# A change to a kernel

A Trainium2 kernel in Tile. Each change is traced through the code before it is run; then its result is given, and at the end why.

## The inputs

From the reference program:

~~~python
D_MODEL = 1024
BATCH = 1
SEQ = 1024
DEPTH = 1
DEC_BATCH = 1
DEC_SEQ = 64
PAST_LEN = 512
CHUNK = 64
D_MIX = D_MODEL
D_SSM = D_MIX // 2
D_POOL = D_MIX - D_SSM
SSM_HEAD_DIM = 64
SSM_HEADS = D_SSM // SSM_HEAD_DIM
SSM_GROUPS = 2
SSM_HPG = SSM_HEADS // SSM_GROUPS
D_STATE = 128
CONV_W = 4
CONV_DIM = D_SSM + 2 * SSM_GROUPS * D_STATE
SSD_BLOCK = CHUNK
POOL_WINDOWS = (2, 4, 8, 16)
N_POOL_GROUPS = len(POOL_WINDOWS)
POOL_GROUP = D_POOL // N_POOL_GROUPS
POOL_HIST = max(POOL_WINDOWS) - 1
D_FF = ((8 * D_MODEL + 2) // 3 + 255) // 256 * 256
D_PLE = 256
IN_COLS = D_SSM + CONV_DIM + SSM_HEADS + D_POOL
EPS = 1e-6
kernel_name = "ssd_pool_hybrid_stream_step"
~~~

The reference program's inputs, by name, type and shape:

~~~text
x_prompt: float32 [1, 1024, 1024]
x_sample: float32 [1, 64, 1024]
state_ssm: float32 [1, 1, 8, 64, 128]
state_conv: float32 [1, 1, 3, 1024]
state_pool: float32 [1, 1, 15, 512]
p_prompt: float32 [1, 1, 1024, 256]
p_sample: float32 [1, 1, 64, 256]
pre_mix_g: float32 [1, 1024]
w_in: float32 [1, 1024, 2056]
conv_w: float32 [1, 4, 1024]
conv_b: float32 [1, 1024]
dt_bias: float32 [1, 8]
a_log: float32 [1, 8]
d_skip: float32 [1, 8]
ssm_norm_g: float32 [1, 512]
pool_w: float32 [1, 4, 128, 128]
pool_b: float32 [1, 4, 128]
pool_scale: float32 [1, 512]
w_out: float32 [1, 1024, 1024]
post_mix_g: float32 [1, 1024]
pre_ffn_g: float32 [1, 1024]
w_gate: float32 [1, 1024, 2816]
w_up: float32 [1, 1024, 2816]
w_down: float32 [1, 2816, 1024]
post_ffn_g: float32 [1, 1024]
w_ple_gate: float32 [1, 1024, 1024]
w_ple_proj: float32 [1, 256, 1024]
ple_norm_g: float32 [1, 1024]
~~~

## The kernel

This version passes the check below. Parts that the changes do not touch are left out, as marked.

~~~python
from contextlib import ExitStack
import concourse.bass as bass
import concourse.tile as tile
from concourse import mybir
from concourse._compat import with_exitstack
F32 = mybir.dt.float32
F32R = mybir.dt.float32r
I32 = mybir.dt.int32
AF = mybir.ActivationFunctionType
ALU = mybir.AluOpType
PSUM = bass.MemoryType.PSUM
P = 128
SEQ = 1024
DEC = 64
T = SEQ + DEC
CH = ((0, 272), (272, 272), (544, 272), (816, 272))
CW = 272
NC = len(CH)
LAST = NC - 1
ORD_X = (0, 1, 2, 3)
ORD_Z = (0, 1, 2, 3)
ORD_F = (0, 1, 2, 3)
ORD_E = (0, 1, 2, 3)
NB_SSD = (3, 5, 7, 9)
POL = (3, 2, 1, 0)
SEQ_IN = '4567pppp'
NZ = 3
XM, XF, XP = 'GGGD', 'GDGD', 'GDDD'
XE = ('AD', 'AD', 'AD', 'AD')
# ... lines 30 to 35 stand in the diff
P_W = 2
P_SSD = 0
P_GATE = 3
P_MIX = 2
P_XP = 3
P_CONV = 3
P_SQ = 1
P_SQM = 0
P_XS = 3
P_SQH = 0
P_DT = 3
P_DTE = 1
# ... lines 48 to 54 stand in the diff
X_LATE = 18
NK = 8
EPS = 1e-6
HIST = 15
CONVW = SEQ + 3 + DEC
EXTW = HIST + SEQ + HIST + DEC
NFF = 22
NSSD = 9
_PCOLS = {}
# ... lines 64 to 76 left out
def chunk_parts(c):
    t0, n = CH[c]
    if c < LAST:
        return ((0, n, 0, t0),)
    return ((0, n - DEC, 0, t0), (n - DEC, DEC, 1, 0))
class Sem:
    def __init__(self, n):
        self.free = n
    def ok(self):
        return self.free > 0
    def take(self):
        assert self.free > 0
        self.free -= 1
    def give(self):
        self.free += 1
class Banks:
    def __init__(self):
        self.order = list(range(8))
        self.pairs = False
        self.held = {}
    @property
    def free(self):
        return len(self.order)
    def ok(self):
        return bool(self.order)
    def ok2(self):
        return any(b ^ 1 in self.order for b in self.order)
    def take(self):
        b = self.order[0]
        if self.pairs:
            b = next((x for x in self.order if x ^ 1 not in self.order), b)
        self.order.remove(b)
        return b
    def take2(self):
        b = min((b for b in (0, 2, 4, 6) if b in self.order and b + 1 in self.order),
                key=lambda b: max(self.order.index(b), self.order.index(b + 1)))
# ... lines 113 to 116 left out
        self.held[id(ap)] = ap, bs
        return ap
    def give(self, ap):
        self.order.extend(self.held.pop(id(ap))[1])
class Slots:
    def __init__(self):
        self.small, self.page, self.held = [], [], {}
    def free(self, page=False):
        return len(self.page) + (0 if page else len(self.small))
    def take(self, name, dtype, page=False):
        q = self.page if page or not self.small else self.small
        slot = q.pop(0)
        pool, tag, width = slot
        t = pool.tile([P, width], dtype, tag=tag, name=name)
        if width > 4 * CW:
            t = t[:, :4 * CW]
        self.held[id(t)] = t, q, slot
        return t
    def give(self, t):
        _, q, slot = self.held.pop(id(t))
        q.append(slot)
class Act:
    def __init__(self, slots, name):
        self.slots = slots
        self.raw = [[slots.take(f"{name}_{s}{h}", F32R, True) for h in range(2)] for s in range(2)]
        self.pages = [[t.rearrange("p (k t) -> p k t", k=4) for t in ts] for ts in self.raw]
    def v(self, s, k, n=None):
        return self.pages[s][k // 4][:, k % 4, :n]
    def give(self):
        for ts in self.raw:
            for t in ts:
                self.slots.give(t)
class Wt:
    def __init__(self, hi, lo, give=None):
        self.t = hi, lo
        self.give = give
    def v(self, s, k):
        return self.t[s][:, k, :]
class At(float):
    pass
class Layout:
    PIECE = 0.92
    def __init__(self):
        self.now = T0
        self.seq = 0
        self.jobs = []
        self.busy = {"A": BA, "D": BD, "G": 0.0}
        self.port = {"E": 0.0, "G": 0.0}
        self.done = 0.0
        self.mem = 0.0
        self.rate = RATE
        self.fill = []
        self.filling = False
    def spawn(self, gen, prio=5):
        self.seq += 1
        job = {"gen": gen, "prio": (prio, self.seq), "t": max(self.now, self.done), "eng": "P", "req": None, "ready": 0.0}
        if self.step(job):
            self.jobs.append(job)
            self.jobs.sort(key=lambda j: j["prio"])
    def step(self, job):
# ... lines 177 to 184 left out
        if not callable(req):
            wait = req[2] if len(req) > 2 else 0
            eng = "D" if req[0] == "E" else req[0]
            job["ready"] = max(job["t"] + (HOP if eng != job["eng"] else HOPS), wait) if isinstance(wait, At) else job["t"] + (0.04 if wait == TW else wait * self.PIECE if wait >= 3 else HOP if eng != job["eng"] else HOPS)
# ... lines 189 to 192 left out
    def tick(self, length=None):
        self.now += (length or self.PIECE / 2)
        far = self.now + AHEAD
        while True:
# ... lines 197 to 231 left out
            start, job = best
# ... lines 233 to 241 left out
    def until(self, cond, what=""):
        n = 0
        while not cond():
            if self.fill and not self.filling and self.fill[0][0]():
                self.filler()
                continue
            self.tick()
            n += 1
            assert n < 500, what
# ... lines 251 to 254 left out
    def drain(self):
        self.until(lambda: not self.jobs, "drain")
@with_exitstack
def trunk(ctx, tc, xT, par, wmix, wdt, poolw, wout, wff, wdn, wpg, wpp, pT, ssm0,
          yT, ssm_o, conv_o, pool_o, h1_d, pool_d, e_d, af_d, ac_d):
    nc = tc.nc
    ve, ac, gp, pe, sy = nc.vector, nc.scalar, nc.gpsimd, nc.tensor, nc.sync
# ... lines 262 to 264 left out
    actp = ctx.enter_context(tc.tile_pool(name="actp", bufs=1))
    slots = Slots()
# ... lines 267 to 275 left out
    lay = Layout()
    spawn, tick, until = lay.spawn, lay.tick, lay.until
    banks = Banks()
# ... lines 279 to 289 left out
    def bankn(q, name):
        if q.n == 2:
            return bank2(name)
        until(banks.ok, name)
        b = banks.take()
        return banks.hold(psall[:, b:b + 1, :CW], b)
# ... lines 296 to 300 left out
    def dma(dst, src, cols):
        sy.dma_start(dst, src)
        return lay.load(cols)
    def dma_add(dst, src, cols):
        gp.dma_start(dst, src, accum_op=ALU.add)
# ... lines 306 to 317 left out
    def sub(eng, lo, src, hi):
        eng.tensor_tensor(lo, src, hi.bitcast(F32), ALU.subtract)
    wsem = Sem(2)
    W = {}
# ... lines 322 to 327 left out
    def wjob(name, src, tag, bufs, ready=None, width=2 * NK * P, raw=None, at=None, free=None, start=None, keep=lambda: 0):
        k = tag_n[tag] = tag_n.get(tag, -1) + 1
        tag_done.setdefault(tag, 0)
        def gen():
# ... lines 332 to 334 left out
            if raw is None:
                yield lambda: wsem.ok() and slots.free() > keep()
                wsem.take()
                rt, raw = small(f"raw_{name}")
                yield ("S", 0, 0)
                at = dma(raw, src, NK * P)
                def free():
                    slots.give(rt)
                    wsem.give()
# ... lines 344 to 372 left out
    def mmt(n):
        return (1.0625 * n + 12) / 2400
    PASSES = ((0, 0), (0, 1), (1, 0))
# ... lines 376 to 382 left out
    def mm3(w, act, L, ks=range(NK)):
        return [(w.v(wi, k), act.v(xi, k, L)) for wi, xi in PASSES for k in ks]
    def run_k(pairs, act, L, have, what):
        left, first = list(range(NK)), True
        while left:
# ... lines 388 to 393 left out
            first = False
            tick(3 * len(pairs) * mmt(L))
    def rstd_job(accs, L, D, name, got, fast=False, rest=None, free=nts.give):
# ... lines 397 to 445 left out
    class Halves:
        def __init__(self, pages):
            self.left, self.halves, self.of, self.stay = pages, [], {}, True
        def ok(self):
            return bool(self.halves) or self.left > 0 and slots.free(True) > 0
        def take(self, name):
            if not self.halves:
                t = slots.take(name, F32, True)
                self.left -= 1
                two = [t[:, 2 * CW * h:2 * CW * h + 2 * CW].rearrange("p (c t) -> p c t", c=2) for h in range(2)]
                for v in two:
                    self.of[id(v)] = t, two
                self.halves.extend(two)
            return self.halves.pop(0)
        def give(self, v):
            self.halves.append(v)
            if not self.stay:
                self.drop()
# ... lines 464 to 471 left out
    n2 = Halves(NN2)
    class SumSq:
        def __init__(self, name, n, then, prio):
            self.name, self.n, self.then, self.prio = name, n, then, prio
            self.acc, self.begun, self.done = None, False, 0
        def add(self, src, used=None):
            spawn(self.job(src, used), self.prio)
        def job(self, src, used):
            first, self.begun = not self.begun, True
            yield lambda: (first or self.acc is not None) and n2.ok()
            sq = n2.take(f"sq_{self.name}")
            yield ("A", 0.65, 1)
            ac.activation(sq, src, AF.Square)
            if used:
                used()
            if first:
                self.acc = sq
            else:
                yield ("E", 0.72)
                ve.tensor_tensor(self.acc, self.acc, sq, ALU.add)
                n2.give(sq)
            self.count()
# ... lines 494 to 503 left out
        def free(self):
            n2.give(self.acc)
    pha = ExitStack()
    keep = pha.enter_context(tc.tile_pool(name="keep", bufs=1, reuse_waits="tile"))
    extp = ctx.enter_context(tc.tile_pool(name="extp", bufs=1, side="right", reuse_waits="tile"))
    class Exts:
        def __init__(self, n):
            self.order, self.held = [f"ext{i}" for i in range(n)], {}
        def ok(self):
            return bool(self.order)
        def give(self, t):
            self.order.append(self.held.pop(id(t))[1])
# ... lines 516 to 521 left out
    erp = early.enter_context(tc.tile_pool(name="erp", bufs=6, side="right", reuse_waits="tile"))
# ... lines 523 to 535 left out
        exts.held[id(t)] = t, tag
# ... lines 537 to 540 left out
    xsem = Sem(6)
# ... lines 542 to 544 left out
    def x_dma(c, k2):
        L = CH[c][1]
        xsem.take()
        raw = erp.tile([P, 2, CW], F32, tag="xr", name=f"xraw{c}_{k2}")
# ... lines 549 to 562 left out
    def dt_evac(ps, c):
        t0, L = CH[c]
# ... lines 565 to 580 left out
        for _, _, used in pair:
# ... lines 582 to 588 left out
        ac.activation(X[c].v(0, k, L), rv, AF.Identity, scale=pcol("pre_mix_g", k))
# ... lines 590 to 612 left out
            (ve if add_e == "D" else gp).tensor_tensor(x_acc[c][:, :L], x_acc[c][:, :L], sq[:, :L], ALU.add)
# ... lines 614 to 618 left out
    def x_rstd(c, acc, fast=False):
        t0, L = CH[c]
# ... lines 621 to 633 left out
    for _ in range(NWARM):
# ... lines 635 to 650 left out
    early_raw[1] = (raw1, dma(raw1, wmix[1], NK * P), lambda: (slots.give(rt1), wsem.give()))
# ... lines 652 to 660 left out
    for i in [1, 2, 3] + MID + [12, 13, 14, 15]:
        r, at, free = early_raw.get(i, (None, None, None))
# ... lines 663 to 691 left out
    def x_job():
        for k2 in range(2):
            x_spawn(ORD_X[1], k2, *xr1[k2], P_XP)
        for c in ORD_X[1:]:
            for k2 in range(2 if c == ORD_X[1] else 0, 4):
                yield xsem.ok
# ... lines 698 to 700 left out
    def proj_evac(ps, c, dst, off_prompt, off_sample, after=None, pre=None):
# ... lines 702 to 725 left out
    def conv_post(i):
        pre = PRE[i]
        dst = xs[:, i] if i < 4 else (bt[:, i - 4] if i < 6 else ct[:, i - 6])
        yield ("A", 1.25, 1)
        ac.activation(dst, pre[:, 0:CONVW], AF.Identity, bias=pcol("conv_b", i), scale=pcol("conv_w", i))
        for w_ in range(1, 4):
# ... lines 732 to 767 left out
    NH = 8 * NSSD
    def ct_(name):
        return keep.tile([P, NH], F32, name=name)
# ... lines 771 to 773 left out
    def pw_job():
        for g in range(2):
            src = pwr[g][:, :2 * P].rearrange("p (g d) -> p g d", g=2)
# ... lines 777 to 783 left out
    def dt_chain():
# ... lines 785 to 794 left out
        s1, s2, s3, s1w = s1w[:, :NH], s2[:, :NH], s3[:, :NH], s1w[:, NH:NH + P]
# ... lines 796 to 807 left out
        ac.activation(s1, s1, AF.Exp, scale=-1.0)
# ... lines 809 to 832 left out
        ve.scalar_tensor_tensor(dta.rearrange(by_c, h=8), dt.rearrange(by_c, h=8), -1.0,
                                ea[:, :8].unsqueeze(1).broadcast_to([P, NSSD, 8]), ALU.mult, ALU.mult)
        for _ in range(2):
# ... lines 836 to 848 left out
        at = dma(ac_d, s1w[:NH], 1)
# ... lines 850 to 864 left out
    def decay(c):
# ... lines 866 to 868 left out
        at = dma(e, ac_d[8 * c:8 * c + 8].partition_broadcast(P), 2 * P)
# ... lines 870 to 876 left out
    def ssd(c):
        sample, first = c == 8, c == 0
        L = DEC if sample else P
        t0 = SEQ + 3 if sample else P * c
# ... lines 881 to 1032 left out
        for c, (t0, L) in enumerate(CH):
# ... lines 1034 to 1082 left out
    zsem = Sem(NZ)
    def z_job(i, c, ps, zz):
        t0, L = CH[c]
        yield zsem.ok
# ... lines 1087 to 1094 left out
        for s, n, v in parts_view(i, c):
            yield ("E", 0.12 + n * 0.00125, 1)
            ve.tensor_tensor(v, v, z[:, s:s + n], ALU.mult)
        zsem.give()
        zz.append(i)
    def gate(c, zz):
        t0, L = CH[c]
        accs = []
        for g in range(2):
# ... lines 1104 to 1110 left out
            yield ("E", 0.45)
            ve.tensor_tensor(acc[:, :L], acc[:, :L], sq[:, :L], ALU.add)
            nts.give()
            accs.append(acc)
        got = []
        yield from rstd_job(accs, L, 256.0, f"g_{c}", got, fast=True, free=lambda: (nts.give(), nts.give()))
        yield lambda: M[c] is not None
# ... lines 1118 to 1125 left out
    def mix_split(c, i):
        for s, n, v in parts_view(i, c):
            yield ("A", 0.12 + n * 0.0012, 1)
            ac.copy(M[c].v(0, i)[:, s:s + n], v)
        for s, n, v in parts_view(i, c):
            yield ("E", 0.12 + n * 0.00125)
            sub(ve, M[c].v(1, i)[:, s:s + n], v, M[c].v(0, i)[:, s:s + n])
        mix_done[c, i] = 1
    def pool_mix(c, i):
        L = CH[c][1]
        yield lambda: ((c, i) in spilled or i in pool_n) and nts.ok()
# ... lines 1137 to 1139 left out
        yield ("S", 0, 3)
        yield from pool_split(c, i, p_, dma(p_[:, :L], pool_d[c][:, i], L))
    def pool_split(c, i, p_, wait=1):
        L = CH[c][1]
        yield ("A", 0.4, wait)
        ac.copy(M[c].v(0, 4 + i, L), p_[:, :L])
        yield ("G", 0.91)
        sub(gp, M[c].v(1, 4 + i, L), p_[:, :L], M[c].v(0, 4 + i, L))
        nts.give()
        mix_done[c, 4 + i] = 1
    for m in range(NK):
        spawn(wjob(f"out_{m}", wout[m], "w" if m < 3 else "pg", 3, start=(lambda: bool(opened)) if m > 4 else None), 3)
    for c in ORD_Z:
# ... lines 1153 to 1162 left out
        M[c] = Act(slots, f"mix{c}")
        for i in range(4):
            spawn(pool_mix(c, i), 2 if c == ORD_Z[0] else 4)
        spawn(gate(c, zz), P_GATE)
    NP = NFF // 2
    FORMS = ("B11", "B21", "T2", "T1", "T3", "T4", "B22")
    MW = {1: ("A11", "B11"), 2: ("A12", "B21"), 3: ("S4", "B22"), 4: ("A22", "T4"),
          5: ("S1", "T1"), 6: ("S2", "T2"), 7: ("S3", "T3")}
# ... lines 1171 to 1178 stand in the diff
        L = CH[c][1]
        flag = []
        used = [0]
        scaled = [0, 0]
        ss2 = SumSq(f"h{c}", 4, lambda: spawn(second(), 0), P_SQH)
        def two(i):
            if XM[i] != "A":
                yield n2.ok
                xr = n2.take(f"xr{c}_{i}")
                yield ("S", 0, 0)
                at = dma(xr, xT[c][:, 2 * i:2 * i + 2], 2 * L)
# ... lines 1190 to 1196 left out
            if XM[i] == "A":
                yield ("S", 0, 0)
                yield ("S", 0, dma_add(v, xT[c][:, 2 * i:2 * i + 2], 2 * L))
            elif XM[i] == "G":
                yield ("G", 1.35, at)
                gp.tensor_tensor(v, v, xr, ALU.add)
            else:
                yield ("E", 0.73, at)
                ve.tensor_tensor(v, v, xr, ALU.add)
            if XM[i] != "A":
                n2.give(xr)
            at = dma(h1_d[c][:, 2 * i:2 * i + 2], v, 2 * L)
            ss2.add(v, lambda: spawn(scale(i, v, at), P_SCL))
        def scale(i, v, at):
            for q in range(2):
                yield ("A", 0.48, at)
# ... lines 1213 to 1232 left out
    def hforms(p):
        raw = {(kh, th): mfp[2 * p + th][kh] for kh in range(2) for th in range(2)}
        b = {key: tiles4(t) for key, t in raw.items()}
        lo = set()
        def form(f, src):
            yield lambda: slots.free(True) >= 2
            ts = [slots.take(f"h{p}_{f}_{s}", F32R, True) for s in range(2)]
            h_need[0] -= 2
            vs = [tiles4(t) for t in ts]
            yield ("A", 1.0, 1)
            ac.copy(vs[0], src)
            def low():
                yield ("E", 1.29)
                sub(ve, vs[1], src, vs[0])
                lo.add(f)
                HF[p][f] = vs, ts
            spawn(low(), 0)
        def add(dst, x, y):
            yield ("E", 1.29)
            ve.tensor_tensor(dst, x, y, ALU.subtract)
        yield lambda: (2 * p, 0) in normed
        yield from form("B11", b[0, 0])
        yield lambda: (2 * p, 1) in normed
        yield from form("B21", b[1, 0])
        yield lambda: (2 * p + 1, 0) in normed and "B11" in lo
        yield from add(b[0, 0], b[0, 1], b[0, 0])
        yield from form("T1", b[0, 0])
        yield lambda: (2 * p + 1, 1) in normed and "T1" in lo
        yield from add(b[0, 0], b[1, 1], b[0, 0])
# ... lines 1262 to 1276 stand in the diff
            ac.activation(mf[:, i % 2 * 2 + q, :], d[:, q, :], AF.Identity, scale=pcol("post_mix_g", 2 * i + q))
        ss.add(d, lambda: banks.give(d))
    class Unit:
        def __init__(self, name, ks, srcs, ready, b, used, keep=False):
# ... lines 1281 to 1287 stand in the diff
            yield lambda: ((not n or late) and rsem.free >= 2
                           and not (n and units[n - 1].keep and not u.keep and len(all_forms) < 7 * n)
                           and slots.free() >= 2 + (h_need[0] if n and not slots.small else 0))
            rsem.take()
            rsem.take()
            ts = [slots.take(f"raw_{u.name}_{h}", F32) for h in range(2)]
            yield ("S", 0, 0)
            vs, at = [], None
            for t, (src, shape) in zip(ts, u.srcs):
                v = t[:, :2 * u.ks * P]
                at = dma(v.rearrange("p (a b n) -> p a b n", b=shape[1], n=P) if len(shape) > 1 else
                         v.rearrange("p (a n) -> p a n", n=P), src, 2 * u.ks * P)
                if len(shape) > 1:
                    v = v.rearrange("p (k h n) -> p h k n", h=2, n=P)
                else:
                    v = v.rearrange("p (h k n) -> p h k n", h=2, n=P)
                vs.append(v)
            u.at = at
            u.a = {"A11": vs[0][:, 0], "A12": vs[0][:, 1], "A21": vs[1][:, 0], "A22": vs[1][:, 1]}
# ... lines 1307 to 1318 stand in the diff
                u.room = [(t, t[:, w * i:w * i + w], left) for i in range(n)]
            t, v, left = u.room.pop(0)
            v = v.rearrange("p (s k n) -> p s k n", s=2, n=P)
            yield ("A", 0.1 + 0.13 * u.ks, u.at)
            ac.copy(v[:, 0], src)
            def give():
# ... lines 1325 to 1347 stand in the diff
        prev = None
        for u in units:
            yield lambda: u.r is not None
# ... lines 1351 to 1357 stand in the diff
            yield from add(u, "A21", "A11", "A21", ALU.subtract)
# ... lines 1359 to 1366 stand in the diff
    class Pass:
        def __init__(self, u, on, ps=(0, 1), last=True, **kw):
            self.u, self.on, self.ps, self.last = u, on, ps, last
# ... lines 1370 to 1375 stand in the diff
        wf, bf = MW[m]
        until(lambda: wf in u.wf, f"{u.name} {wf}")
        until(lambda: all(u.ready(bf, p) for p in q.ps), f"{u.name} {bf}")
        w = u.wf[wf]
        for k in range(u.ks):
            for wi, xi in PASSES:
                for p in q.ps:
                    pe.matmul(d[:, p - q.ps[0], :], w.v(wi, k), u.b(bf, xi, p, k), start=start and not k and not wi and not xi,
                              stop=k == u.ks - 1 and wi == 1, skip_group_check=True)
            tick(3 * q.n * mmt(CW))
        if q.last:
            u.wf.pop(wf).give()
        for p in q.ps:
            u.used(bf, p)
        q.on(q, m)
    A_DONE = {}
    def evac(q, m):
        tA, tD = (0.65, 0.73) if q.n == 2 else (0.42, 0.45)
        sl, pl, gate = q.sl, q.pl, q.gate is None
        def finish(blk, t):
            if gate:
# ... lines 1397 to 1399 left out
                ac.activation(t[:, sl], t[:, sl], AF.Silu)
                q.a[blk] = t
            else:
                yield lambda: blk in q.gate.a
                g = q.gate.a[blk]
                yield ("E", tD)
                ve.tensor_tensor(g[:, sl], g[:, sl], t[:, sl], ALU.mult)
                n2.give(t)
                q.a[blk] = g
        def snap(name):
            if not q.twin:
                yield n2.ok
            t = q.twin.t[name] if q.twin else n2.take(f"n_{q.u.name}_{name}")
            yield ("A", tA, 1)
            ac.copy(t[:, sl], q.Z[:, pl])
# ... lines 1415 to 1428 left out
        def direct():
            if gate:
                if q.twin:
                    yield lambda: "21" in q.twin.a
                else:
                    yield n2.ok
                t = q.twin.a["21"] if q.twin else n2.take(f"n_{q.u.name}_21")
                yield ("A", tA, 1)
                ac.activation(t[:, sl], q.Z[:, pl], AF.Silu)
            else:
                yield lambda: "21" in q.gate.a
                t = q.gate.a["21"]
# ... lines 1441 to 1443 left out
            q.a["21"] = t
        if m in (1, 6, 7):
            spawn(snap({1: "s1", 6: "u2", 7: "u3"}[m]), 0)
        elif m == 2:
            spawn(plus("s1", q.W, "11"), 0)
        elif m == 3:
            spawn(plus("u2", q.X, "12"), 0)
        elif m == 4:
# ... lines 1452 to 1457 stand in the diff
        tA, tD = (0.65, 0.73) if q.n == 2 else (0.42, 0.45)
        lo = set()
        def form(f, t):
            yield lambda: afs.ok() and slots.free(True) >= 1
            afs.take()
            pg = slots.take(f"a{j}_{f}", F32R, True)
            v = pg.rearrange("p (s c t) -> p s c t", s=2, c=2)
            yield ("A", tA, 1)
            ac.copy(v[:, 0, sl], t[:, sl])
            def low():
                yield ("E", tD)
                sub(ve, v[:, 1, sl], t[:, sl], v[:, 0, sl])
                lo.add(f)
                yield ("S", 0, 0)
                dst = af_d[j][FORMS.index(f)].rearrange("p (s c t) -> p s c t", s=2, c=2)
                for s in range(2):
# ... lines 1474 to 1492 stand in the diff
        yield from form("T1", a11)
        yield from add(a12, a22, a12)
        yield from form("T3", a12)
        yield lambda: "B22" in lo
        yield from add(a22, a22, a11)
        yield from form("T2", a22)
        yield lambda: "B21" in lo
        yield from add(a21, a21, a22)
        yield from form("T4", a21)
        for f, t in (("T1", a11), ("T3", a12), ("T2", a22), ("T4", a21)):
            yield lambda: f in lo
            n2.give(t)
    PT = {}
    p_done = set()
# ... lines 1507 to 1515 left out
    def p_piece(c):
        p, th = c // 2, c % 2
        yield n2.ok
        t = n2.take(f"p{c}")
        yield ("S", 0, 0)
        at = dma(t, pT[c], 2 * CW)
        yield ("A", 0.65, at)
        ac.copy(PT[p, 0][1][:, :, th], t)
        yield ("E", 0.73)
        sub(ve, PT[p, 1][1][:, :, th], t, PT[p, 0][1][:, :, th])
        n2.give(t)
        p_done.add(c)
    def proj_ready(c, m):
        return lambda: c in p_done and f"pp{m // 4}" in W and len(banks.order) > 2
    def proj_group(c, m):
        def emit():
            w = getw(f"pp{m // 4}")
            ps = bank(f"ppj{c}_{m}")
            run([(w.v(wi, 2 * (m % 4) + k), PT[c // 2, xi][1][:, k, c % 2]) for wi, xi in PASSES for k in range(2)],
                ps[:, :CW], CW)
            def job():
                yield nts.ok
                e_ = nt(f"e{c}_{m}")
                yield ("A", 0.39, 1)
                ac.copy(e_, ps[:, :CW])
                banks.give(ps)
                yield ("S", 0, 0)
                dma(e_d[c][:, m], e_, CW)
                spawn(give_later(nts, 4), 5)
            spawn(job(), 0)
# ... lines 1546 to 1552 left out
    def h_used(f, p):
        h_left[p, f] -= 1
        if not h_left[p, f]:
            for t in HF[p][f][1]:
                slots.give(t)
    units1 = []
    for j in range(NP):
        for g in range(2):
            units1.append(Unit(f"{'gu'[g]}{j}", 4, [(wff[2 * j + h, g], (8,)) for h in range(2)],
                               lambda f, p: f in HF[p], lambda f, s, p, k: HF[p][f][0][s][:, k, :], h_used, keep=j + g == 0))
    passes = []
    for j in range(NP):
        gate = None
        for ps in ((0,), (1,)) if j == 0 else ((0, 1),):
# ... lines 1567 to 1587 stand in the diff
            for j in js:
                a_left[j, f] -= 1
                if not a_left[j, f]:
                    slots.give(AFT[j, f][0])
                    asem.give()
        return used
    after = [None]
    def accum(q, m):
        tA, tD = (0.65, 0.73) if q.n == 2 else (0.42, 0.45)
        sl, pl, i = q.sl, q.pl, q.i
        def step(h, th, src, flag, give, final):
            v = F[i, th][:, h]
            if (h, th, q.ps) in q.new:
                q.new.remove((h, th, q.ps))
                yield ("A", tA, 1)
                ac.copy(v[:, sl], src[:, pl])
            else:
                yield ("D", tD, 1)
                ve.tensor_tensor(v[:, sl], v[:, sl], src[:, pl], ALU.add)
            if flag:
                q.f.add(flag)
            if give:
                banks.give(src)
            if final and q.final:
                for p in q.ps:
                    after[0](2 * p + th, 2 * i + h)
        args = {1: (0, 0, q.Z, "s1", 0, 0), 2: (0, 0, q.W if m == 2 else None, "", 1, 1), 6: (0, 1, q.Z, "u2", 0, 0),
                5: (1, 1, q.X if m == 5 else None, "x1", 0, 0), 7: (1, 1, q.Z, "u3", 0, 1),
                4: (1, 0, q.Z, "", 1, 1), 3: (0, 1, q.X if m == 3 else None, "", 1, 1)}[m]
        spawn(step(*args), 0)
    WINDOWS = [(1, 0, 1), (2, 0, 2), (3, 0, 3), (0, 0, 4), (1, 1, 5), (2, 2, 6), (3, 3, 7), (0, 4, 8),
               (1, 5, 9), (2, 6, 9), (3, 7, 11), (0, 8, 11), (1, 9, 11), (2, 9, 11)]
    units2, passes2 = [], []
    seen = set()
    for i, j0, j1 in WINDOWS:
        js = range(j0, j1)
        u = Unit(f"d{i}_{j0}", j1 - j0, [(wdn[2 * i + h][:, j0:j1], (j1 - j0, 2)) for h in range(2)],
                 lambda f, p, js=js: all((j, f) in AFT for j in js),
                 lambda f, s, p, k, j0=j0: AFT[j0 + k, f][1][:, s, p, :], a_used(js), keep=j0 >= 9)
        units2.append(u)
        passes2.append(Pass(u, accum, i=i, new={(h, th, (0, 1)) for h in range(2) for th in range(2)} if i not in seen else set(),
                            final=j1 == NP))
        seen.add(i)
    tail2 = [q.u for q in passes2[-2:]]
    passes2[-2:] = [Pass(u, accum, (p,), last=p == 1, i=int(u.name[1]), new=set(), final=True) for p in range(2) for u in tail2]
    sums = {}
    begun, outd = [], {}
    def out_tile(c, m):
# ... lines 1636 to 1638 left out
        if m % 4 == 0 and len(mfp.setdefault(c, [])) == m // 4:
            until(lambda: slots.free(True) >= 1, "mf")
            mfp[c].append(slots.take(f"mixf{c}_{m // 4}", F32, True))
# ... lines 1642 to 1649 left out
    banks.pairs = True
    for c in ORD_F:
        L = CH[c][1]
        if c == ORD_F[0]:
            until(lambda: all((ORD_F[0], i) in mix_done for i in (4, 5, 6, 7, 0, 1)), "mix0a")
        else:
            until(lambda: all((c, i) in mix_done for i in range(NK)), f"mix{c}")
        if c == ORD_F[0]:
            held = bank2("po0")
            for m in range(2):
                w = getw(f"out_{m}")
                mms = mm3(w, M[ORD_F[0]], L, ks=(4, 5, 6, 7, 0, 1))
                for i, (lhsT, rhs) in enumerate(mms):
                    pe.matmul(held[:, m], lhsT, rhs, start=i == 0, stop=False)
                    if i % 3 == 2:
                        tick(3 * mmt(L))
            until(lambda: all((ORD_F[0], i) in mix_done for i in range(NK)), "mix0b")
            for m in range(2):
                w = getw(f"out_{m}")
                mms = mm3(w, M[ORD_F[0]], L, ks=(2, 3))
                for i, (lhsT, rhs) in enumerate(mms):
                    pe.matmul(held[:, m], lhsT, rhs, start=False, stop=i == 5)
                tick(6 * mmt(L))
        for m in range(4, NK) if c in begun else range(NK):
            out_tile(c, m)
            if c == ORD_F[0] and m == 3:
                c1 = ORD_F[1]
                begun.append(c1)
                until(lambda: all((c1, i) in mix_done for i in range(NK)), "mix1")
                for m1 in range(4):
                    out_tile(c1, m1)
                until(lambda: len(mix_done) == 8 * NC, "mixall")
                pha.close()
                pgp = ctx.enter_context(tc.tile_pool(name="pgp", bufs=1, reuse_waits="tile"))
                slots.page[:0] = [(pgp, f"g{NPA + i}", 4 * CW) for i in range(NPG)]
                opened.append(1)
                lay.rate = RATE_F
                for c_ in ORD_F[:2]:
                    mfp[c_].append(slots.take(f"mixf{c_}_1", F32, True))
# ... lines 1689 to 1693 left out
        if c == ORD_F[0]:
            spawn(raw_stream(units1 + units2), 1)
            spawn(weight_stream(units1 + units2), 1)
        if c == ORD_F[2]:
            late.append(1)
        if c == ORD_F[1]:
            for q in range(2):
                spawn(wjob(f"pp{q}", wpp[q], "pg", 9), 0)
            spawn(load_p(), 0)
            for c_ in range(NC):
# ... lines 1704 to 1715 stand in the diff
                    ph3[0] = lay.now
                if q is passes[0]:
                    while lay.fill:
                        until(lay.fill[0][0], "fill")
                        if lay.fill:
                            lay.filler()
                if q in passes2 and (q.i, 0) not in F:
                    for th in range(2):
                        until(lambda: slots.free(True) >= 1, "F")
                        F[q.i, th] = slots.take(f"f{q.i}_{th}", F32, True).rearrange("p (h c t) -> p h c t", h=2, c=2)
# ... lines 1726 to 1748 stand in the diff
            if qs and qs[-1] is passes2[-1]:
                banks.pairs = False
            prev = qs
    def fv(c, m):
        return F[m // 2, c % 2][:, m % 2, c // 2, :]
    H2 = [None] * NC
    h2_k = [[] for _ in range(NC)]
    E = [None] * NC
    def fp2(c, i):
        return F[i, c % 2][:, :, c // 2, :]
    def post_ffn(c, ss, prio):
# ... lines 1760 to 1764 left out
        def two(i):
# ... lines 1766 to 1769 left out
            if XF[i] != "A":
                yield n2.ok
                hr = n2.take(f"hr{c}_{i}")
                yield ("S", 0, 0)
                at = dma(hr, h1_d[c][:, 2 * i:2 * i + 2], 2 * L)
# ... lines 1775 to 1777 left out
            if XF[i] == "A":
                yield ("S", 0, 0)
                yield ("S", 0, dma_add(v, h1_d[c][:, 2 * i:2 * i + 2], 2 * L))
            elif XF[i] == "G":
                yield ("G", 1.35, at)
                gp.tensor_tensor(v, v, hr, ALU.add)
            else:
                yield ("E", 0.73, at)
                ve.tensor_tensor(v, v, hr, ALU.add)
            if XF[i] != "A":
                n2.give(hr)
            hi, lo = (H2[c].pages[s_][i // 2][:, i % 2 * 2:i % 2 * 2 + 2] for s_ in range(2))
            yield ("A", 0.65)
            ac.copy(hi, v)
            yield ("E", 0.72)
            sub(ve, lo, v, hi)
# ... lines 1794 to 1800 left out
    def post_ple(c, ss, rest):
        L = CH[c][1]
        flag = []
        yield from rstd_job(ss.halves(), L, 1024.0, f"e{c}", flag, rest=rest, free=lambda x=None: n2.give(ss.acc if x is None else x))
        r = flag[0]
        left = [4]
        how = XP if rest is None else XL
        def two(i):
            e = E[c][i // 2][:, i % 2 * 2:i % 2 * 2 + 2]
            yield ("D", 0.72)
            ve.tensor_tensor(e, e, r[:, :L].unsqueeze(1).broadcast_to([P, 2, L]), ALU.mult)
            if how[i] == "P":
# ... lines 1813 to 1816 left out
                ac.copy(e, yps[i])
                banks.give(yps[i])
            elif how[i] == "G":
                yield ("G", 1.35)
                gp.tensor_tensor(e, e, fp2(c, i), ALU.add)
            else:
                yield ("E", 0.73)
# ... lines 1824 to 1847 left out
    after[0] = f_ready
    for m in range(NK):
        spawn(wjob(f"pg_{m}", wpg[m], "pg", 9, start=lambda: lay.now >= ph3[0],
                   keep=lambda: 0 if H2[ORD_E[0]] else 4), 3)
# ... lines 1852 to 1859 left out
    banks.pairs = True
    for c in ORD_E:
        t0, L = CH[c]
        until(lambda: h2_k[c], f"h2_{c}")
        until(lambda: slots.free(True) >= 2, "E")
        E[c] = [tiles4(slots.take(f"E{c}_{h}", F32, True)) for h in range(2)]
# ... lines 1866 to 1868 left out
        for i in range(4):
# ... lines 1870 to 1875 left out
            def job(i=i, d=d, c=c, e=e, sume=sume, scale=scale):
                yield n2.ok
                sg = n2.take(f"sg{c}_{i}")
                yield ("A", 0.65, 1)
                ac.activation(sg, d, AF.Sigmoid)
                banks.give(d)
                yield lambda: (c, i) in EL
                yield ("E", 0.73, EL[c, i][1])
                ve.tensor_tensor(e, EL[c, i][0], sg, ALU.mult)
                n2.give(EL[c, i][0])
                n2.give(sg)
                sume.add(e, lambda: [spawn(scale(q), 0) for q in range(2)])
# ... lines 1888 to 1937 left out
    lay.drain()
def kernel(**inputs):
# ... lines 1940 to 2006 left out
    h1_d = [nc.dram_tensor(f"h1_{c}_dram", xc[c].shape, F32).ap() for c in range(NC)]
    e_d = [nc.dram_tensor(f"e_{c}_dram", xc[c].shape, F32).ap() for c in range(NC)]
    pool_d = [nc.dram_tensor(f"pool_{c}_dram", (P, 4, n), F32).ap() for c, (_, n) in enumerate(CH)]
    af_d = [nc.dram_tensor(f"af_{j}_dram", (7, P, 4 * CW), F32).ap() for j in range(NFF // 2)]
    ac_d = nc.dram_tensor("ac_dram", (72, P), F32).ap()
# ... lines 2012 to 2026 left out
~~~

## The check

Each version is built for the chip and then run in the instruction-level simulator with its race detector on. The run must end, and the outputs must be finite and agree with the reference within bounds. A version can fail by a data race, a semaphore race, a deadlock, NaN or inf, wrong values, a read of memory that it has not written, or a refusal by the build. The simulator fills memory that was never written with NaN and refuses most reads of bytes that still belong to an earlier tile. Tile gives a tile its slot at its first write; tiles of one tag take their slots in the order in which the code first writes them, while other ready work may be reordered; a deadlock over slots is found when the kernel is built.

## Change 1, to the kernel above

~~~diff
--- before.py
+++ after.py
@@ -30,6 +30,7 @@
 XL = 'GPDD'
 NWARM, LW = 5, 256
 NWF, NAF, NAP, NN2 = 8, 3, 28, 6
+JV, NRAW = 1, 4
 NPA, NPG = 20, 18
 P_POOL = 3
 P_DEC = 4
@@ -48,7 +49,7 @@
 P_DTC = 4
 P_SCL = 0
 FAST_M, FAST_H = (3,), (3,)
-RATE, RATE_F = 500.0, 680.0
+RATE, RATE_F, RATE_2 = 500.0, 680.0, 740.0
 T0, BA, BD = 1.0, 2.0, 6.0
 HOP, HOPS, AHEAD, PLATE, EPSL = 0.2, 0.0, 0.5, 0.1, 0.2
 TW = -1
@@ -1171,8 +1172,9 @@
     mfp = {}
     normed = set()
     HF = [{}, {}]
-    h_left = {(p, f): 2 * NP for p in range(2) for f in FORMS}
+    h_left = {(p, f): 2 * JV if f == "B21" else 2 * NP for p in range(2) for f in FORMS}
     h_need = [28]
+    HV, v_raw, v_left = {}, {}, {f: NP - JV for f in FORMS}
     def tiles4(t):
         return t.rearrange("p (k t) -> p k t", k=4)
     def post_mix(c, mf, ss):
@@ -1262,15 +1264,55 @@
         yield from form("T2", b[0, 0])
         yield from add(b[0, 1], b[1, 1], b[0, 1])
         yield from form("T3", b[0, 1])
+        yield lambda: "T2" in lo
+        yield from add(b[0, 0], b[1, 0], b[0, 0])
+        def free():
+            for f, key in (("T3", (0, 1)), ("T4", (0, 0)), ("B22", (1, 1)), ("B21", (1, 0))):
+                yield lambda: f in lo
+                if f == "B21":
+                    v_raw[p] = raw[key], b[key]
+                else:
+                    slots.give(raw[key])
+        spawn(free(), 0)
+        yield from form("T4", b[0, 0])
+        yield from form("B22", b[1, 1])
+    def vforms():
+        yield lambda: len(v_raw) == 2 and not h_left[0, "B21"] and not h_left[1, "B21"]
+        b = {(kh, p): v_raw[p][1][:, 2 * kh:2 * kh + 2] for kh in range(2) for p in range(2)}
+        lo = set()
+        def form(f, src):
+            yield lambda: slots.free(True) >= 1
+            pg = slots.take(f"hv_{f}", F32R, True)
+            v = pg.rearrange("p (s k t) -> p s k t", s=2, k=2)
+            yield ("A", 0.65, 1)
+            ac.copy(v[:, 0], src)
+            def low():
+                yield ("E", 0.73)
+                sub(ve, v[:, 1], src, v[:, 0])
+                lo.add(f)
+                HV[f] = v, pg
+            spawn(low(), 2)
+        def add(dst, x, y):
+            yield ("E", 0.73)
+            ve.tensor_tensor(dst, x, y, ALU.subtract)
+        yield from form("B11", b[0, 0])
+        yield from form("B21", b[1, 0])
+        yield lambda: "B11" in lo
+        yield from add(b[0, 0], b[0, 1], b[0, 0])
+        yield from form("T1", b[0, 0])
+        yield lambda: "T1" in lo
+        yield from add(b[0, 0], b[1, 1], b[0, 0])
+        yield from form("T2", b[0, 0])
+        yield from add(b[0, 1], b[1, 1], b[0, 1])
+        yield from form("T3", b[0, 1])
         yield lambda: "B21" in lo
         yield from add(b[1, 0], b[1, 0], b[0, 0])
-        def free():
-            for f, key in (("T2", (0, 0)), ("T3", (0, 1)), ("T4", (1, 0)), ("B22", (1, 1))):
-                yield lambda: f in lo
-                slots.give(raw[key])
-        spawn(free(), 0)
         yield from form("T4", b[1, 0])
+        yield lambda: "T4" in lo and "T2" in lo
+        slots.give(v_raw[0][0])
         yield from form("B22", b[1, 1])
+        yield lambda: "B22" in lo and "T3" in lo
+        slots.give(v_raw[1][0])
     def out_evac(c, i, d, mf, ss):
         for q in range(2):
             yield ("A", 0.49, 1)
@@ -1281,7 +1323,15 @@
             self.name, self.ks, self.srcs, self.ready, self.b, self.used = name, ks, srcs, ready, b, used
             self.keep = keep
             self.wf, self.lo, self.r, self.room, self.forms = {}, set(), None, [], 0
-    rsem, wfs = Sem(4), Sem(NWF)
+            self.v, self.vg, self.open = False, None, 2
+    class Quad:
+        def __init__(self, g, u):
+            self.name, self.ks, self.keep, self.of = f"v{u.name}", 2, False, (g, u)
+            self.wf, self.lo, self.room, self.forms = {}, set(), [], 0
+        def begin(self):
+            self.at = 0
+            self.a = {f"A{m + 1}{k + 1}": self.of[m].a["A12"][:, 2 * k:2 * k + 2] for m in range(2) for k in range(2)}
+    rsem, wfs = Sem(NRAW), Sem(NWF)
     all_forms, late = [], []
     def raw_stream(units):
         for n, u in enumerate(units):
@@ -1307,12 +1357,13 @@
             u.r = ts
     def weight_stream(units):
         def form(u, f, src):
-            if not u.keep:
+            quad = isinstance(u, Quad)
+            if not u.keep and not quad:
                 yield wfs.ok
                 wfs.take()
             if not u.room:
                 yield lambda: slots.free() >= 1 + (h_need[0] if u is not units[0] and not slots.small else 0)
-                t, w, n = slots.take(f"w_{u.name}_{f}", F32R), 2 * u.ks * P, 4 // u.ks if u.keep else 1
+                t, w, n = slots.take(f"w_{u.name}_{f}", F32R), 2 * u.ks * P, 4 // u.ks if u.keep or quad else 1
                 n = min(n, 7 - u.forms)
                 u.forms += n
                 left = [n]
@@ -1325,23 +1376,37 @@
                 left[0] -= 1
                 if not left[0]:
                     slots.give(t)
-                if not u.keep:
+                if not u.keep and not quad:
                     wfs.give()
             def low():
                 yield ("E", 0.15 + 0.134 * u.ks)
                 sub(ve, v[:, 1], src, v[:, 0])
                 u.lo.add(f)
                 u.wf[f] = Wt(v[:, 0], v[:, 1], give)
-                all_forms.append(f)
+                if not quad:
+                    all_forms.append(f)
                 for n, fs in enumerate((("S2", "S4"), ("S3", "S1"))):
                     if f in fs and all(x in u.lo for x in fs):
-                        slots.give(u.r[n])
+                        if quad:
+                            u.of[n].open -= 1
+                            r = None if u.of[n].open else u.of[n].r[0]
+                        elif n or not u.v:
+                            r = u.r[n]
+                        else:
+                            u.open -= 1
+                            r = None if u.open else u.r[0]
+                        if r is None:
+                            continue
+                        slots.give(r)
                         rsem.give()
             spawn(low(), 1)
         def add(u, dst, x, y, op):
             yield ("E", 0.15 + 0.135 * u.ks, 1)
             ve.tensor_tensor(u.a[dst], u.a[x], u.a[y], op)
         def last(u):
+            if u.v:
+                yield from form(u, "S4", u.a["A11"])
+                return
             yield lambda: "A12" in u.lo
             yield from add(u, "A12", "A12", "A11", ALU.subtract)
             yield from form(u, "S4", u.a["A12"])
@@ -1351,7 +1416,8 @@
             yield from form(u, "A11", u.a["A11"])
             if prev and not prev.keep:
                 yield from last(prev)
-            yield from form(u, "A12", u.a["A12"])
+            if not u.v:
+                yield from form(u, "A12", u.a["A12"])
             yield from form(u, "A22", u.a["A22"])
             yield lambda: "A22" in u.lo
             yield from add(u, "A22", "A21", "A22", ALU.add)
@@ -1359,8 +1425,29 @@
             yield lambda: "A11" in u.lo
             yield from add(u, "A11", "A22", "A11", ALU.subtract)
             yield from form(u, "S2", u.a["A11"])
+            if u.v:
+                yield lambda: "S2" in u.lo
+                yield from add(u, "A11", "A12", "A11", ALU.subtract)
+            v = u.vg
+            if v:
+                v.begin()
+                for f in ("A11", "A12", "A22"):
+                    yield from form(v, f, v.a[f])
+                yield lambda: "A22" in v.lo
+                yield from add(v, "A22", "A21", "A22", ALU.add)
+                yield from add(v, "A21", "A11", "A21", ALU.subtract)
+                yield lambda: "A11" in v.lo
+                yield from add(v, "A11", "A22", "A11", ALU.subtract)
             yield from form(u, "S1", u.a["A22"])
+            if v:
+                yield from form(v, "S2", v.a["A11"])
+                yield from form(v, "S1", v.a["A22"])
             yield from form(u, "S3", u.a["A21"])
+            if v:
+                yield from form(v, "S3", v.a["A21"])
+                yield lambda: "A12" in v.lo
+                yield from add(v, "A12", "A12", "A11", ALU.subtract)
+                yield from form(v, "S4", v.a["A12"])
             if u.keep:
                 yield from last(u)
             prev = u
@@ -1370,6 +1457,7 @@
             self.n = len(ps)
             self.sl, self.pl = slice(ps[0], ps[-1] + 1), slice(0, self.n)
             self.f, self.t = set(), {}
+            self.v, self.first = None, False
             self.__dict__.update(kw)
     def product(q, m, d, start):
         u = q.u
@@ -1452,6 +1540,46 @@
             spawn(direct(), 0)
         if m == 1 and not gate:
             spawn(aforms(q), 2)
+    def vproduct(q, m):
+        wf, bf = MW[m]
+        d = q.W[:, 0 if m in (1, 6, 7, 4) else 1, :]
+        until(lambda: wf in q.v.wf, f"{q.v.name} {wf}")
+        until(lambda: bf in HV, f"{q.v.name} {bf}")
+        if m in V_AFTER:
+            until(lambda: V_AFTER[m] in q.vd, f"{q.v.name} v{V_AFTER[m]}")
+        w, b = q.v.wf[wf], HV[bf][0]
+        for k in range(2):
+            for wi, xi in PASSES:
+                pe.matmul(d, w.v(wi, k), b[:, xi, k, :], start=m in (1, 2, 5) and not k and not wi and not xi,
+                          stop=k == 1 and wi == 1, skip_group_check=True)
+            tick(3 * mmt(CW))
+        q.v.wf.pop(wf).give()
+        v_left[bf] -= 1
+        if not v_left[bf]:
+            slots.give(HV[bf][1])
+        def job():
+            t = (q.gate if m in (1, 2, 6, 3) else q).t["s1"][:, 0 if m in (1, 2, 4) else 1]
+            yield lambda: "s1" in q.f
+            yield ("D", 0.45, 1)
+            ve.tensor_tensor(t, t, d, ALU.add)
+            q.vd.add(m)
+            if len(q.vd) == 7:
+                banks.give(q.W)
+            if m in (1, 2, 6, 3) and q.vd >= {1, 2, 6, 3}:
+                t = q.gate.t["s1"]
+                yield ("A", 0.65)
+                ac.activation(t, t, AF.Silu)
+                q.gate.a["11"] = t
+            if m in (4, 5, 7) and q.vd >= {4, 5, 7}:
+                t = q.t["s1"]
+                yield lambda: "11" in q.gate.a
+                g = q.gate.a["11"]
+                yield ("E", 0.73)
+                ve.tensor_tensor(g, g, t, ALU.mult)
+                n2.give(t)
+                q.a["11"] = g
+        spawn(job(), 0)
+    V_AFTER = {6: 1, 5: 2, 7: 6, 3: 5, 4: 7}
     afs = Sem(NAF)
     def aforms(q):
         j, sl = q.j, q.sl
@@ -1474,19 +1602,19 @@
                     dma(dst[:, s, sl], v[:, s, sl].bitcast(F32), q.n * CW)
                 A_DONE[j, f] = A_DONE.get((j, f), 0) + q.n
                 t0 = lay.now
-                yield lambda: lay.now >= t0 + 4
+                yield lambda: lay.now >= t0 + (4 if j < NP - 1 else 10)
                 slots.give(pg)
                 afs.give()
             spawn(low(), 2)
         def add(dst, x, y):
             yield ("E", tD)
             ve.tensor_tensor(dst[:, sl], x[:, sl], y[:, sl], ALU.subtract)
-        yield lambda: "11" in q.a
-        yield from form("B11", q.a["11"])
-        yield lambda: "22" in q.a
-        yield from form("B22", q.a["22"])
-        yield lambda: "21" in q.a
-        yield from form("B21", q.a["21"])
+        for f, k in (("B11", "11"), ("B22", "22"), ("B21", "21"))[1 if q.v else 0:]:
+            yield lambda: k in q.a
+            yield from form(f, q.a[k])
+        if q.v:
+            yield lambda: "11" in q.a
+            yield from form("B11", q.a["11"])
         yield lambda: "12" in q.a and "B11" in lo
         a11, a12, a21, a22 = (q.a[k] for k in ("11", "12", "21", "22"))
         yield from add(a11, a12, a11)
@@ -1567,21 +1695,27 @@
             gate = Pass(units1[2 * j], evac, ps, last=ps[-1] == 1, j=j, gate=None, a={}, twin=gate)
             passes.append(gate)
         passes.append(Pass(units1[2 * j + 1], evac, j=j, gate=gate, a={}, twin=None))
+        if j >= JV:
+            gate.first = True
+            for u in units1[2 * j:2 * j + 2]:
+                u.v = True
+            u.vg = passes[-1].v = Quad(*units1[2 * j:2 * j + 2])
+            passes[-1].vd = set()
     F = {}
     AFT, a_left = {}, {}
     asem = Sem(NAP)
-    f_need = [8 - 2 * min(j, 4) for j in range(NP)]
     def a_stream():
         for j in range(NP):
             yield lambda: not j or units2[j].r is not None
             for n, f in enumerate(FORMS):
-                yield lambda: asem.ok() and slots.free(True) > (4 if not j else f_need[j]) and A_DONE.get((j, f)) == 2 and (not j and len(A_DONE) > 35 or lay.now >= ph2[0] - 30)
+                yield lambda: asem.ok() and slots.free(True) > (4 if not j else 8 - len(F)) and A_DONE.get((j, f)) == 2 and (not j and len(A_DONE) > 35 or lay.now >= ph2[0] - 30)
                 asem.take()
                 pg = slots.take(f"al{j}_{f}", F32R, True)
-                yield ("S", 0, 0)
-                dma(pg.bitcast(F32), af_d[j][n], 4 * CW)
+                yield ("S", 0, a_at[-4] if len(a_at) >= 4 else 0)
+                a_at.append(dma(pg.bitcast(F32), af_d[j][n], 4 * CW))
                 a_left[j, f] = 8
                 AFT[j, f] = pg, pg.rearrange("p (s c t) -> p s c t", s=2, c=2)
+    a_at = []
     ph2, ph3 = [1e9], [1e9]
     def a_used(js):
         def used(f, p):
@@ -1704,12 +1838,16 @@
                 for m in range(NK):
                     lay.fill.append((proj_ready(c_, m), proj_group(c_, m)))
     spawn(hforms(1), 0)
+    if JV < NP:
+        spawn(vforms(), 2)
     spawn(a_stream(), 1)
     def ffn():
         groups = [[q] for q in passes + passes2[:-4]] + [passes2[-4:-2], passes2[-2:], []]
         prev = []
         for qs in groups:
             for q in qs:
+                if q is passes[-4]:
+                    lay.rate = RATE_2
                 if q is passes[-1]:
                     ph2[0] = lay.now + 21
                 if q is passes2[-5]:
@@ -1726,23 +1864,36 @@
                 q.Z = bankn(q, f"z_{q.u.name}")
                 product(q, 1, q.Z, True)
             for q in prev:
+                if q.v:
+                    vproduct(q, 4)
                 until(lambda: "u3" in q.f, "u3")
                 product(q, 4, q.Z, False)
             for q in prev:
                 until(lambda: "x1" in q.f, "x1")
                 product(q, 3, q.X, False)
             for q in qs:
-                q.W = bankn(q, f"w_{q.u.name}")
-                product(q, 2, q.W, True)
+                if not q.v and not q.first:
+                    q.W = bankn(q, f"w_{q.u.name}")
+                    product(q, 2, q.W, True)
             for q in qs:
                 until(lambda: "s1" in q.f, "s1")
                 product(q, 6, q.Z, False)
+                if q.v:
+                    q.W = bankn(q, f"w_{q.u.name}")
+                    vproduct(q, 1)
+                    vproduct(q, 2)
             for q in qs:
                 q.X = bankn(q, f"x_{q.u.name}")
                 product(q, 5, q.X, True)
+                if q.v:
+                    vproduct(q, 6)
+                    vproduct(q, 5)
             for q in qs:
                 until(lambda: "u2" in q.f, "u2")
                 product(q, 7, q.Z, False)
+                if q.v:
+                    vproduct(q, 7)
+                    vproduct(q, 3)
             if qs and qs[-1] is passes[-1]:
                 n2.stay = False
                 n2.drop()
~~~

### Trace

1. The diff, hunk by hunk.
- Constants: `JV, NRAW = 1, 4` and `RATE_2` are added; `rsem` stays at 4.
- `h_left` for `B21` drops from 22 to 2. `HV`, `v_raw` and `v_left` are new.
- `hforms`: T4 moves to raw block `b[0, 0]`, and the B21 raw pages go to `v_raw`.
- `vforms` is new: 7 F32R pages.
- `Unit.v/vg/open` and `Quad` are new. `weight_stream` gets quad forms, skips A12, keeps S4 in A11, and changes the raw release.
- `vproduct` is new and uses both banks of `q.W` and the `s1` halves.
- `aforms`: B11 is formed last for v passes, and the last hold is longer.
- `a_stream`: `8 - len(F)` replaces `f_need`, and `a_at` paces the issue.
- `ffn`: M2 is skipped for j >= 1 and vproducts are inserted.

2. T4 in `hforms`. Before: `add(b[1,0], b[1,0], b[0,0])`, that is B21 - T2. Now `add(b[0, 0], b[1, 0], b[0, 0])` gives the same value in b00. Does it destroy T2 before its split is issued? `yield lambda: "T2" in lo` stands in front. b00 goes back only once "T4" is in `lo`, and b10 stays intact as B21. Closed.

3. `h_left[p,"B21"] = 2`. At j=0 the gate runs as passes (0,) and (1,), so p=0 and p=1 get one use each, and the up pass adds one for each. The total is 2 per p, so `h_used` frees the pages after j=0. For j >= 1, product 2 is skipped by `if not q.v and not q.first`; both flags are set for `j >= JV`, gate `first` and up `v`. No later reader of `HF[p]["B21"]` remains.

4. `vforms` algebra. b[kh,p] is half of the four k blocks of page p. T1 = B12-B11, T2 = B22-T1, T3 = B22-B12, T4 = B21-T2, each written in place. B11 is overwritten after "B11" in lo, T1 after "T1" in lo, and B21 after "B21" in lo. Does `add(b[0,1], b[1,1], b[0,1])` clobber B12 too early? Its readers (T1's add) were issued earlier, and Tile orders issued accesses. v_raw[0] holds b(0,0) and b(1,0), forms B11, T1, T2, B21, T4; it is freed after T4 and T2. v_raw[1] holds b(0,1) and b(1,1), forms T3 and B22, freed after both. Closed.

5. Weights. For a v unit, A22 becomes S1, A21 becomes S3, A11 becomes S2. Then after "S2" in lo, `add(u, "A11", "A12", "A11")` makes S4 = A12 - S2 in A11, leaving A12 whole. For the up unit this add precedes `v.begin()`, so the quad's in-place changes of up.A12 come after its read. The gate's A12 is read by its own add one iteration earlier. Quad: S1 = A21+A22 after A22's split, S3 = A11-A21, S2 = S1-A11 after A11's split, S4 = A12-S2 after A12's split. All agree with the first level. Width: ks=2 gives w=512 and two forms per tile, 1024 columns, the width a ks=4 form already uses.

6. Raw release. Quad S2/S4 decrement `of[0].open` and S3/S1 decrement `of[1].open`; each unit's own S2/S4 is the other count. These are exactly the readers of raw 0. Can `rsem` (4) block? At the end of up j, the quad has freed gate raw 0 and S1/S3 have freed up raw 1; up raw 0 waits for S4, issued after the next unit's A11. Held is 1, so the next load of 2 fits (3). Then S4 returns one. While up loads, gate raw 0 plus 2 gives 3. No cycle.
The `len(all_forms) < 7 * n` guard acts only behind a keep unit followed by a non-keep one, n=1, where unit 0 gives 7 forms. Shorter counts later do not matter.

7. Order of weight forms against products. Stream in up: A11, gate S4, A22, S2, vA11, vA12, vA22, S1, vS2, vS1, S3, vS3, vS4, next A11, S4. Use: M1, gate M4 and M3, M6, v1, v2, M5, v6, v5, M7, v7, v3, next M1, v4, M4, M3. No product needs a form that lies behind forms blocked by `wfs`.

8. `vproduct` sums. W0 holds M1, M1+M6, +M7, +M4. W1 holds M2, then restarts as M5, then +M3. Additions: gate half 0 gets M1 and M2; gate half 1 gets U2 and M5+M3; up half 1 gets M5 and U3; up half 0 gets U3+M4. All four Winograd outputs are right. Each chain step waits through `V_AFTER` for the previous read to be issued.
Does `start` at m=5 clear the W0 sum? The Trainium skill's PSUM page states that `first_mm` clears a whole 2 KiB bank; the two halves come from `bank2`, whose `take2` picks banks b and b+1, so W0's bits survive. Two engines on one bank are ordered by Tile's bank tracking.

9. `s1` readiness. The snap fills `s1` from Z and the gate's `s1` was waited on before its product 6; the up job yields on `"s1" in q.f`. Silu waits for {1,2,6,3} and then sets `q.gate.a["11"]`. The final multiply waits for that. Operands: SBUF t plus one PSUM d, legal on the vector engine. W is given back once, at seven entries.

10. Banks. At the next gate Z, W and X of the up pass are held, 6 banks, and the new Z makes 8. v4, M4 and M3 then release them before any further request. At the up pass, gate Z and X plus up Z is 6, then W. It fits.

11. `n2` halves: 12. The gate keeps 4 and up 3 (s1 longer than before, to v4); the next gate adds 4, then up 3, for which the former up's 3 are given back. `aforms` takes B22 and B21 first and B11 last, matching the late "11". It fits if a page is free.

12. Pages. g0 to g37 is 38. Fixed in phase 1: 28-4 h forms, 7 HV, 6 for n2, together 37, where it was 34. Weights and `aforms` share the rest with the small slots. During `vforms`: 24+2+6 forms+6 = 38 at the tightest. The number of small slots is left out, so starvation of `aforms` by the weight stream can neither be shown nor excluded.

13. `a_stream`: `a_at` is bound before the spawn, and the first four trips pass 0. `8 - len(F)` equals the pages F still needs. The DRAM write precedes the read through `A_DONE == 2`.

14. Weighing. Algebra, in-place order, release counts, banks and raw slots all close. The riskiest new access is the m=5 restart in W1 beside the live W0 chain, closed by the bank pair of `take2`. What remains open is slot pressure, which would show as the `assert n < 500` in `until` while the kernel is traced. The forecast is a pass.

Verdict before the run: it passes the check (chance of passing: 66 in 100).

### Result

The version passed the check.

## Why change 1 passed

A near version deadlocked:

~~~text
DeadlockException: Deadlock detected!
Tile raw_d0_0_1_10199 (needed by I-10201, InstDMACopy from kernel.py::303) is waiting for a slot of tag 'g4' of pool 'actp' (bufs=1); all of that tag's slots are held by h1_T4_1_5001.
Tile raw_g2_0_5542 (needed by I-5544, InstDMACopy from kernel.py::303) is waiting for a slot of tag 'm3' of pool 'actp' (bufs=1); all of that tag's slots are held by raw_u1_0_5163.
Tile al0_B11_9676 (needed by I-9678, InstDMACopy from kernel.py::303) is waiting for a slot of tag 'g6' of pool 'actp' (bufs=1); all of that tag's slots are held by h0_B11_0_4126.
[cut]
~~~

From that version to this one:

~~~diff
--- before.py
+++ after.py
@@ -1324,5 +1324,5 @@
             self.keep = keep
             self.wf, self.lo, self.r, self.room, self.forms = {}, set(), None, [], 0
-            self.v, self.vg = False, None
+            self.v, self.vg, self.open = False, None, 2
     class Quad:
         def __init__(self, g, u):
@@ -1389,9 +1389,14 @@
                     if f in fs and all(x in u.lo for x in fs):
                         if quad:
-                            slots.give(u.of[n].r[0])
+                            u.of[n].open -= 1
+                            r = None if u.of[n].open else u.of[n].r[0]
                         elif n or not u.v:
-                            slots.give(u.r[n])
+                            r = u.r[n]
                         else:
+                            u.open -= 1
+                            r = None if u.open else u.r[0]
+                        if r is None:
                             continue
+                        slots.give(r)
                         rsem.give()
             spawn(low(), 1)
@@ -1745,5 +1750,6 @@
                 4: (1, 0, q.Z, "", 1, 1), 3: (0, 1, q.X if m == 3 else None, "", 1, 1)}[m]
         spawn(step(*args), 0)
-    WINDOWS = [(1,0,1),(2,0,2),(3,0,3),(0,0,4),(1,1,5),(2,2,6),(3,3,7),(0,4,8),(1,5,9),(2,6,9),(3,7,11),(0,8,11),(1,9,11),(2,9,11)]
+    WINDOWS = [(1, 0, 1), (2, 0, 2), (3, 0, 3), (0, 0, 4), (1, 1, 5), (2, 2, 6), (3, 3, 7), (0, 4, 8),
+               (1, 5, 9), (2, 6, 9), (3, 7, 11), (0, 8, 11), (1, 9, 11), (2, 9, 11)]
     units2, passes2 = [], []
     seen = set()
~~~

The place most likely to break is the release of a unit's raw tile 0. It has two late readers: the unit's own `S4`, read from `A11`, and the quad, which reads `A12`. `u.of[n].open -= 1` and `u.open -= 1` start from 2, so the tile is given back only after both.

The near version gave `u.of[n].r[0]` once the quad's pair was split and did `continue` for the unit's own pair. For an up unit, the quad's `S1` and `S3` come before the own `S4`, because `last(prev)` is traced after the next unit's `form(u, "A11", ...)`. Its raw 0 therefore went back early.

The message shows `raw_g2_0_5542` waiting for tag `m3`, held by `raw_u1_0_5163`. The ScalarE copy for g2's `A11` needs that load, and u1's `S4` copy, which with its VectorE split is the last to read the held tile, is traced behind it. If the build keeps that traced order on ScalarE, whose queue is strict FIFO by the skill page, the circle closes. That middle link is likely, since the message names the tiles but not the copies, and Tile may reorder other ready work. The `raw_d0_0` and `al0_B11` waits are likely consequences.

The rule comes from the code and the task's slot rule: where the build keeps the traced order on an engine, a slot may be re-issued only if its last reader there is traced ahead of anything on that engine that waits on the new tile. The `WINDOWS` edit only reformats.

On a chip. No chip run of this version is shown, and a pass in the simulator leaves that open.

The trace in hindsight. The forecast was right. Step 6 decided it: "These are exactly the readers of raw 0" holds for both counts.

False: step 6, "While up loads, gate raw 0 plus 2 gives 3". After the earlier up unit's `S4`, the gate can still hold both raws, so `rsem.free >= 2` lets up load and 4 are held, exactly `NRAW`.

Step 14 ranked the m=5 restart as riskiest; the near version's run shows that the raw release was a place that really broke.

Steps 11 and 12 left slot pressure open, 12 on left-out lines; 37 and 38 recount correctly. The pass settles that the build finds no slot deadlock.

To carry over. When a change adds a second reader stream to a shared tile, list every late reader in trace order. Check that the slot is given back only after the last one, ahead of any instruction that waits on the slot's next tile.
